# A change to a kernel

A Trainium2 kernel in Tile for eight cores. Each change is traced through the code before it is run; then its result is given, and at the end why.

## The inputs

From the reference program:

~~~python
D_MODEL = 1024
BATCH = 1
SEQ = 512
DEPTH = 1
MIX_WIDTH = D_MODEL
FNET_WIDTH = MIX_WIDTH // 2
FNET_GROUPS = 4
FNET_GROUP_DIM = FNET_WIDTH // FNET_GROUPS
HEAD_DIM = 64
N_Q_HEADS = (MIX_WIDTH - FNET_WIDTH) // HEAD_DIM
N_KV_HEADS = 2
GQA_GROUP = N_Q_HEADS // N_KV_HEADS
ATTN_WIDTH = N_Q_HEADS * HEAD_DIM
KV_WIDTH = N_KV_HEADS * HEAD_DIM
IN_WIDTH = FNET_WIDTH + ATTN_WIDTH + 2 * KV_WIDTH
D_FF = 2752
GRID_W = 64
AXIS_DIM = HEAD_DIM // 2
ROPE_THETA = 10000.0
Q_BLOCK = 128
EPS = 1e-6
kernel_name = "hybrid_fnet_gqa_axial_macaron_encoder"
_drawn_inputs = setup_float32
def setup_float32(seed: int = 0) -> dict:
    key = jax.random.key(0)
    ks = jax.random.split(key, 20)
    D, F = D_MODEL, D_FF
    nrm = lambda k, shape, fan_in: jax.random.normal(k, shape, jnp.float32) * fan_in ** -0.5
    gain = lambda k, n: 1.0 + 0.05 * jax.random.normal(k, (n,), jnp.float32)
    return {
        "x": jax.random.normal(ks[0], (BATCH, SEQ, D), jnp.float32),
        "ffn1_norm": gain(ks[1], D),
        "ffn1_w_gate": nrm(ks[2], (D, F), D),
        "ffn1_w_up": nrm(ks[3], (D, F), D),
        "ffn1_w_down": nrm(ks[4], (F, D), F),
        "mix_norm": gain(ks[5], D),
        "w_in": nrm(ks[6], (D, IN_WIDTH), D),
        "fnet_w": nrm(ks[7], (FNET_GROUPS, FNET_GROUP_DIM, FNET_GROUP_DIM), FNET_GROUP_DIM),
        "fnet_b": 0.02 * jax.random.normal(ks[8], (FNET_GROUPS, FNET_GROUP_DIM), jnp.float32),
        "q_norm": gain(ks[9], HEAD_DIM),
        "k_norm": gain(ks[10], HEAD_DIM),
        "w_out": nrm(ks[11], (MIX_WIDTH, D), MIX_WIDTH),
        "ffn2_norm": gain(ks[12], D),
        "ffn2_w_gate": nrm(ks[13], (D, F), D),
        "ffn2_w_up": nrm(ks[14], (D, F), D),
        "ffn2_w_down": nrm(ks[15], (F, D), F),
        "final_norm": gain(ks[16], D),
    }
def setup_float32(seed=0):
    import zlib
    import numpy as np
    out = dict(_drawn_inputs(seed))
    spreads = {}
    factors = {'fnet_b': 4.642, 'q_norm': 8.0, 'k_norm': 8.0, 'ffn2_norm': 3.19}
    for name, (base, spread) in spreads.items():
        noise = np.random.default_rng([zlib.crc32(name.encode()), seed]).standard_normal(out[name].shape)
        drawn = base * np.exp(spread * noise) if base else spread * noise
        out[name] = __import__('jax').numpy.asarray(drawn.astype(out[name].dtype))
    for name, factor in factors.items():
        out[name] = (out[name] * factor).astype(out[name].dtype)
    return out
def setup_inputs():
    return {k: jnp.asarray(v).astype(jnp.bfloat16) for k, v in setup_float32(0).items()}
~~~

## The kernel

This version passes the check below. Parts that the changes do not touch are left out, as marked.

~~~python
import math
import numpy as np
import ml_dtypes
import concourse.bass as bass
import concourse.tile as tile
from concourse import mybir
BF = mybir.dt.bfloat16
FH = mybir.dt.float16
F32 = mybir.dt.float32
A = mybir.AluOpType
AF = mybir.ActivationFunctionType
AX = mybir.AxisListType
ALL8 = ("core_a", "core_b", "hbm")
GROUPS = [list(range(8))]
EPS = 1e-6
D = 1024
FS = 344
KS = 1.0 / math.sqrt(64 * EPS)
PIECES = [(0, 2), (2, 2), (4, 3), (7, 1)]
FT = [(0, 128), (128, 128), (256, 88)]
def input_shard_spec():
    return {
        "ffn1_w_gate": (None, ALL8),
        "ffn1_w_up": (None, ALL8),
        "ffn1_w_down": (ALL8, None),
        "ffn2_w_gate": (None, ALL8),
        "ffn2_w_up": (None, ALL8),
        "ffn2_w_down": (ALL8, None),
    }
def _tables():
    bf = ml_dtypes.bfloat16
    ident = np.eye(128)
    t = np.arange(512)
    n = np.arange(128)
    R, a, p = n[:, None] // 16, np.arange(4)[None, :], n[:, None] % 16
# ... lines 36 to 47 left out
    rope = np.zeros((8, 128, 2, 64), np.float32)
# ... lines 49 to 54 left out
    prot = np.zeros((128, 128))
# ... lines 56 to 60 left out
    bd = np.kron(np.eye(2), np.ones((64, 64)))
# ... lines 62 to 65 left out
    pm = np.zeros((128, 128), np.float32)
# ... lines 67 to 69 left out
def kernel(tc, ins, outs):
    with tc.manual_schedule():
        _kernel(tc, ins, outs)
def _kernel(tc, ins, outs):
# ... lines 74 to 81 left out
    V, SC, PE = nc.vector, nc.scalar, nc.tensor
    mm = PE.matmul
    with tc.sbuf_pool(name="sb", bufs=1) as sb, tc.sbuf_pool(name="wk", bufs=2) as wk, \
            tc.psum_pool(name="pa", bufs=6) as pa, tc.psum_pool(name="pb", bufs=2) as pbp:
        def PA(shape=(128, 512), dt=F32):
            return pa.tile(list(shape), dt, name="A", tag="A")
        def PB(shape=(128, 512), dt=F32):
            return pbp.tile(list(shape), dt, name="B", tag="B")
        def S(name, shape, dt=BF):
            return sb.tile(list(shape), dt, name=name)
        cb = S("cb", [128, 1008])
        ident, ccT, scT, prot, bd, sel, half = (
            cb[:, 0:128], cb[:, 128:256], cb[:, 256:384], cb[:, 384:512], cb[:, 512:640], cb[:, 640:880], cb[:, 880:1008])
# ... lines 95 to 103 left out
        fw = S("fw", [128, 4, 128])
        csw = S("csw", [128, 4, 128])
        rope = S("rope", [128, 2, 64], F32)
        pm = S("pm", [128, 128], F32)
        gf = S("gf", [128, 128])
        ones = S("ones", [128, 128])
        c_eps = S("c_eps", [128, 2], F32)
        V.memset(ones[:], 1.0)
        V.memset(c_eps[:, 0:1], EPS)
        V.memset(c_eps[:, 1:2], 0.0)
        ceps = S("ceps", [128, 128], F32)
        V.memset(ceps[:], EPS / 128)
        c64 = S("c64", [128, 1])
        V.memset(c64[:], 1.0 / 64)
        od = S("od", [128, 128])
        V.memset(od[:], 1.0 / D)
        xs = xin.rearrange("(j p) d -> p j d", p=128)
        kp = lambda n: ins[n].rearrange("(k p) f -> p k f", p=128)
        g1r, u1r, g2r, u2r = kp("ffn1_w_gate"), kp("ffn1_w_up"), kp("ffn2_w_gate"), kp("ffn2_w_up")
        SC.dma_start(out=cb[:, 0:128], in_=cb_d[:, 0:128])
        SC.dma_start(out=gst1[:], in_=ins["ffn1_norm"].rearrange("(k p) -> k p", p=128))
        SC.dma_start(out=x_sb[:, :, 128:256], in_=xs[:, :, 128:256])
        for nm, r0 in (("mix_norm", 0), ("ffn2_norm", 8)):
            nc.gpsimd.dma_start(out=gst[r0:r0 + 8, :], in_=ins[nm].rearrange("(k p) -> k p", p=128))
        nc.gpsimd.dma_start(out=gst[18:22, :], in_=ins["fnet_b"][:, :])
        for r0, nm in ((16, "q_norm"), (17, "k_norm")):
# ... lines 130 to 132 left out
        def ld(out, in_, after=None):
            i = nc.sync.dma_start(out=out, in_=in_)
            if after is not None:
                tc.add_manual_dep(i.ins, after.ins.name, mybir.DependencyInfo(
                    mybir.DependencyClass.Sync, mybir.DependencyReason.DATA), reason="pace")
        def ldx(q):
            ld(x_sb[:, :, q * 256:(q + 1) * 256], xs[:, :, q * 256:(q + 1) * 256])
        def ldw(q):
            ld(wg1[:, 2 * q:2 * q + 2, :], g1r[:, 2 * q:2 * q + 2, :])
            ld(wu1[:, 2 * q:2 * q + 2, :], u1r[:, 2 * q:2 * q + 2, :])
# ... lines 143 to 164 left out
        def ld_wo1():
            for k in range(4):
                ld(wo[:, k, :], wor[:, k, :])
        def ld_wo2(after):
            for g in range(2):
                for h in range(2):
                    ld(wo[g * 64:g * 64 + 64, 4 + 2 * h:6 + 2 * h, :],
                       ins["w_out"][512 + g * 256 + h * 128:640 + g * 256 + h * 128, :].rearrange("(i p) d -> p i d", p=64),
                       after)
        def ld_w2(q, after):
            ld(wg2[:, 2 * q:2 * q + 2, :], g2r[:, 2 * q:2 * q + 2, :], after)
            ld(wu2[:, 2 * q:2 * q + 2, :], u2r[:, 2 * q:2 * q + 2, :], after)
        def ld_wd2(after):
            ld(pm[:], pm_d[:, :], after)
            ld(wd2[:, 0, :], ins["ffn2_w_down"][0:128, :])
            ld(wd2[:, 1, :], ins["ffn2_w_down"][128:256, :])
            ld(wd2[0:88, 2, :], ins["ffn2_w_down"][256:344, :])
            ld(gf[:], ins["final_norm"].rearrange("(e o f) -> e o f", o=1, f=128).to_broadcast([8, 16, 128]))
        ld_wo1()
        pidv = V.partition_id()
        ysend = [S("ysend%d" % i, [128, 8, n * 64]) for i, (d0, n) in enumerate(PIECES)]
        yrecv = [S("yrecv%d" % i, [128, 8, n * 64]) for i, (d0, n) in enumerate(PIECES)]
        kT = S("kT", [128, 8, 64], FH)
        uv = S("uv", [128, 320])
        uvall = S("uvall", [128, 8, 320])
        hsend = S("hsend", [128, 2, 8, 32])
        hall = S("hall", [128, 2, 2, 8, 128])
        rsend = S("rsend", [128, 2, 32], F32)
# ... lines 193 to 196 left out
        oall = S("oall", [128, 4, 1024])
        def rsqrt(dst, src, scale, bias=None, e=-0.5):
            n = src.shape[0]
            SC.activation(dst, src, AF.Ln, bias=c_eps[0:n, 0:1] if bias is None else bias, scale=scale)
            SC.activation(dst, dst, AF.Exp, scale=e)
        with tc.collective(replica_groups=GROUPS, sems=24,
                           shared_outs=[y[:] for y in yrecv] + [kT[:], uvall[:], hall[:], rall[:], zrecv[:], oall[:]]) as cc:
            sems = iter(cc.sems)
            def exch(dst, src, **kw):
                s = next(sems)
                inc = cc.remote_dma_broadcast_einops(dst, src, remote_sem=s, **kw)
                cc.wait_inc(s, inc, acquire=[dst])
            dm = PB()
            wm = ones[:].unsqueeze(1).to_broadcast([128, 4, 128])
# ... lines 211 to 228 left out
            def up_k(pg, k, rhs, wg, wu):
                for f, (f0, fn) in enumerate(FT):
                    mm(pg[f][0][0:fn, :], wg[:, k, f0:f0 + fn], rhs(k), start=k == 0, stop=False)
                    m = mm(pg[f][1][0:fn, :], wu[:, k, f0:f0 + fn], rhs(k), start=k == 0, stop=False)
                return m
            def up_f(pg, f, rhs, wg, wu, k0, k1=8, last=True):
                f0, fn = FT[f]
                for b, w in ((0, wg), (1, wu)):
                    for k in range(k0, k1):
                        mm(pg[f][b][0:fn, :], w[:, k, f0:f0 + fn], rhs(k), start=False, stop=k == 7)
            def up_evac(pg, f, rb, hT, dt):
                f0, fn = FT[f]
                gr = wk.tile([128, 512], dt, name="gr", tag="gr")
                ur = wk.tile([128, 512], dt, name="ur", tag="ur")
                sg = wk.tile([128, 512], dt, name="sg", tag="sg")
                V.tensor_tensor(gr[0:fn, :], pg[f][0][0:fn, :], rb[0:fn, :], A.mult)
                SC.activation(sg[0:fn, :], gr[0:fn, :], AF.Silu)
                V.tensor_tensor(ur[0:fn, :], pg[f][1][0:fn, :], rb[0:fn, :], A.mult)
                V.tensor_tensor(hT[0:fn, f, :], ur[0:fn, :], sg[0:fn, :], A.mult)
# ... lines 248 to 252 left out
            for k in range(5):
                up_k(pg, k, rhs1, wg1, wu1)
                xtr(k + 2)
                if k in (1, 2):
                    j = 2 * (k - 1)
                    jk = wk.tile([128, 1024], BF, name="junk", tag="junk")
                    SC.activation(jk[:], x_sb[:, j, :], AF.Square, accum_out=ss[:, j:j + 1])
                    jk = wk.tile([128, 1024], BF, name="junk", tag="junk")
# ... lines 261 to 286 left out
            for f in range(3):
                up_evac(pg, f, rb1, hT1, FH)
                if f == 0:
                    V.tensor_copy(gt[:], gp[:])
            SC.preload_act_table_set("natural_log_exp_and_others")
            def dn(yp, dc, f, start, stop):
                f0, fn = FT[f]
                mm(yp[:], wd1[0:fn, f, dc * 128:(dc + 1) * 128], hT1[0:fn, f, :], start=start, stop=stop)
            def yevac(yp, dc):
                pc = [i for i, (d0, n) in enumerate(PIECES) if d0 <= dc < d0 + n][0]
                d0, n = PIECES[pc]
                c = dc - d0
                yv = yp[:].rearrange("p (s t) -> p s t", s=8)
                dst = ysend[pc][:, :, c * 64:c * 64 + 64]
                if dc == 7:
                    V.tensor_copy(dst[:, 0:4, :], yv[:, 0:4, :])
                    i = SC.copy(dst[:, 4:8, :], yv[:, 4:8, :])
                else:
                    i = V.tensor_copy(dst, yv) if dc % 2 == 0 else SC.copy(dst, yv)
                if c == n - 1:
                    exch(yrecv[pc][:], ysend[pc][:], rearrange="R P S F -> S P R F")
                return i
            NY = 5
# ... lines 310 to 313 left out
            for dc in range(NY):
                dn(yps[dc], dc, 2, False, True)
                yevac(yps[dc], dc)
            xoT = S("xoT", [128, 8, 64])
            rxo, rx2 = S("rxo", [128, 64], F32), S("rx2", [128, 64], F32)
            pq, pk = S("pq", [128, 128], FH), S("pk", [128, 128], FH)
            idf = S("idf", [128, 128], F32)
            V.tensor_copy(idf[:], ident)
            V.tensor_copy(rxo[:], rb1[:, bass.ds(pidv * 64, 64)])
            V.tensor_tensor(rx2[:], rxo[:], rxo[:], A.mult)
            for dc in range(NY, 8):
                yp = PA()
                for f in range(3):
                    dn(yp, dc, f, f == 0, f == 2)
                lasty = yevac(yp, dc)
            xop = PB((128, 512), BF)
            for k in range(8):
                PE.transpose(xop[:, k * 64:(k + 1) * 64], xo[:, k * 128:(k + 1) * 128], ident[0:64, 0:64])
            V.tensor_copy(xoT[:], xop[:].rearrange("p (k t) -> p k t", k=8))
            gx = S("gx", [128, 8, 64], F32)
            V.tensor_tensor(gx[:], gm.unsqueeze(2).to_broadcast([128, 8, 64]), rxo[:].unsqueeze(1).to_broadcast([128, 8, 64]), A.mult)
            ld_wo2(lasty)
            x1b = S("x1b", [128, 8, 64], FH)
            xr = S("xr", [128, 8, 64], FH)
            sq = S("sq", [128, 8, 64])
            x1f = S("x1f", [128, 8, 64], F32)
            bcn = lambda ap, n: ap.unsqueeze(1).to_broadcast([128, n, 64])
            def xsum(pc):
                d0, n = PIECES[pc]
                sl = slice(d0, d0 + n)
                xp3 = PB((128, n, 64)) if pc < 2 else PA((128, n, 64))
                xp = xp3[:].rearrange("p k t -> p (k t)")
                for r in range(8):
                    mm(xp, half, yrecv[pc][:, r, :], start=r == 0, stop=False)
                mm(xp, ident, xoT[:, sl, :].rearrange("p k t -> p (k t)"), start=False, stop=True)
                V.tensor_tensor(x1b[:, sl, :], xp3[:], gx[:, sl, :], A.mult)
                SC.copy(x1f[:, sl, :], xp3[:])
                return xp3
            def xsq(pc, xp3):
                d0, n = PIECES[pc]
                sl = slice(d0, d0 + n)
                V.tensor_tensor(xr[:, sl, :], xp3[:], bcn(rxo[:], n), A.mult)
                nc.gpsimd.tensor_tensor(sq[:, sl, :], xr[:, sl, :], xr[:, sl, :], A.mult)
            def umm(k, parts):
                for p in parts:
                    for g in range(2):
                        ph = slice(g * 64, g * 64 + 64)
                        if p == "k":
                            mm(kp[ph, :], win[:, k, 1024 + g * 64:1088 + g * 64], x1b[:, k, :], start=k == 0, stop=k == 7)
                        elif p == "v":
                            mm(uvp[ph, 256:320], x1b[:, k, :], win[:, k, 1152 + g * 64:1216 + g * 64], start=k == 0, stop=False)
                        elif p == "u":
                            mm(uvp[ph, 0:256], x1b[:, k, :], win[:, k, g * 256:g * 256 + 256], start=False, stop=k == 7)
                    if p == "q":
                        for i in range(4):
                            for g in range(2):
                                ph = slice(g * 64, g * 64 + 64)
                                mm(qkp[ph, i, :], win[:, k, 512 + g * 256 + i * 64:576 + g * 256 + i * 64], x1b[:, k, :],
                                   start=k == 0 and i == 0, stop=k == 7 and i == 3)
            for pc in range(2):
                xsq(pc, xsum(pc))
            m1, m2 = S("m1", [128, 4, 128]), S("m2", [128, 4, 128])
            for tab, m in ((ccT, m1), (scT, m2)):
                fwp = PA()
                mm(fwp[:], tab, fw[:].rearrange("p g d -> p (g d)"))
                SC.copy(m[:], fwp[:].rearrange("p (g d) -> p g d", g=4))
            xl = [xsum(pc) for pc in (2, 3)]
            xsq(2, xl[0])
            xsq(3, xl[1])
            V.tensor_scalar(gq[:], gt[:, 16:17], 0.125, None, A.mult)
            V.tensor_scalar(pk[:], prot, gk, None, A.mult)
            V.tensor_scalar(pq[:], prot, gq[:], None, A.mult)
            kp, qkp, uvp = PA((128, 64)), PA((128, 4, 64)), PA((128, 320))
            for k in range(8):
                umm(k, "k")
            k16, ksq, kc = S("k16", [128, 64], FH), S("ksq", [128, 64]), S("kc", [128, 64], FH)
            q16, qsT = S("q16", [128, 4, 64], FH), S("qsT", [128, 2, 4, 32])
            t1, t2 = S("t1", [128, 4, 64], F32), S("t2", [128, 4, 64], F32)
            tk1, tk2 = S("tk1", [128, 64], F32), S("tk2", [128, 64], F32)
            er, swk = S("er", [128, 2, 2, 32]), S("swk", [128, 64], F32)
            rc, swq = S("rc", [128, 1], F32), S("swq", [128, 4], F32)
            qT = S("qT", [128, 2, 4, 32], FH)
            ht = lambda ap: ap.rearrange("p (h t) -> p h t", h=2)
            iht = lambda ap: ap.rearrange("p i (h t) -> p i h t", h=2)
            kk, qq = kp[:], qkp[:]
            rpk, spk = PA((128, 64)), PA((128, 64))
            ssb, ssc = PB((128, 64)), PB((128, 1))
            SC.activation(ksq[:], kk, AF.Square, scale=KS)
            SC.activation(k16[:], kk, AF.Copy)
            umm(0, "q")
            umm(1, "q")
            for ps, last in ((spk, False), (ssb, True)):
                mm(ps[:], ceps[:], rx2[:], start=True, stop=False)
                for k in range(8):
                    mm(ps[:], od[:], sq[:, k, :], start=False, stop=last and k == 7)
                if not last:
                    mm(ps[:], bd, ksq[:], start=False, stop=True)
                    mm(rpk[:], pk[:], k16[:])
            for k in range(2, 8):
                umm(k, "q")
            for k in range(8):
                for g in range(2):
                    ph = slice(g * 64, g * 64 + 64)
                    if k == 0:
                        mm(ssc[ph, :], rx2[:], ceps[:, 0:1], start=True, stop=False)
                    mm(ssc[ph, :], sq[:, k, :], od[:, 0:1], start=False, stop=k == 7)
            for k in range(3):
                umm(k, "vu")
            V.scalar_tensor_tensor(tk1[:], kk, gk, rope[:, 0, :], A.mult, A.mult)
            rsqrt(swk[:], spk[:], EPS, bias=c_eps[:, 1:2])
            V.tensor_tensor(tk2[:], rpk[:], rope[:, 1, :], A.mult)
            V.tensor_tensor(tk1[:], tk1[:], tk2[:], A.add)
            SC.activation(q16[:], qq, AF.Copy)
            rpq = PA((128, 4, 64))
            mm(rpq[:], pq[:], q16[:])
            V.tensor_tensor(kc[:], tk1[:], swk[:], A.mult)
            exch(kT[:], kc[:], repeat="R p f -> S p R f")
            V.scalar_tensor_tensor(t1[:], qq, gq[:], bcn(rope[:, 0, :], 4), A.mult, A.mult)
            SC.activation(qsT[:].rearrange("p h i t -> p i h t"), iht(qq), AF.Square, scale=KS)
            SC.activation(er[:], ht(ssb[:]).unsqueeze(2).to_broadcast([128, 2, 2, 32]), AF.Copy)
            V.tensor_tensor(t2[:], rpq[:], bcn(rope[:, 1, :], 4), A.mult)
            V.tensor_tensor(qT[:].rearrange("p h i t -> p i h t"), iht(t1[:]), iht(t2[:]), A.add)
            for k in range(3, 8):
                umm(k, "vu")
            rsqrt(rc[:], ssc[:], 1.0, bias=c_eps[:, 1:2])
            sq4 = PB((128, 4))
            for h in range(2):
                for ip in range(2):
                    t = 2 * h + ip
                    for g in range(2):
                        ph = slice(g * 64, g * 64 + 64)
                        mm(sq4[ph, t:t + 1], qsT[ph, h, 2 * ip:2 * ip + 2, :].rearrange("p i t -> p (i t)"), ones[ph, 0:1], start=True, stop=False)
                        mm(sq4[ph, t:t + 1], er[ph, h, :, :].rearrange("p i t -> p (i t)"), c64[ph, :], start=False, stop=True)
            uvi = SC.activation(uv[:], uvp[:], AF.Copy, scale=rc[:])
            exch(uvall[:], uv[:], repeat="R (a p) f -> S (R p) a f", sizes={"a": 8})
            rsqrt(swq[:], sq4[:], EPS, bias=c_eps[:, 1:2])
            xps = [PA((128, 8, 32)) for _ in range(2)]
            catT = S("catT", [128, 2, 8, 32])
            nm, sm = S("nm", [128, 4], F32), S("sm", [128, 4], F32)
            st = {}
            def resid(h):
                mm(xps[h][:], idf[:], x1f[:, :, h * 32:h * 32 + 32], start=True, stop=False)
            def score(t):
                scp = PA()
                for g in range(2):
                    ph = slice(g * 64, g * 64 + 64)
                    m0 = mm(scp[ph, :], qT[ph, t // 2, 2 * (t % 2):2 * (t % 2) + 2, :].rearrange("p i t -> p (i t)"),
                            kT[ph, :, :].rearrange("p r (a t) -> p a r t", a=4))
                st[t] = scp
                return m0
            def smax(t):
                V.reduce_max(nm[:, t:t + 1], st[t][:], axis=AX.X)
                V.tensor_scalar(nm[:, t:t + 1], nm[:, t:t + 1], swq[:, t:t + 1], -1.0, A.mult, A.mult)
            def sexp(t):
                pr = S("pr%d" % t, [128, 4, 128])
                SC.activation(pr[:].rearrange("q a p -> q (a p)"), st[t][:], AF.Exp, bias=nm[:, t:t + 1], scale=swq[:, t:t + 1],
                              accum_out=sm[:, t:t + 1])
                st[t] = pr
            def rd(t):
                V.reciprocal(sm[:, t:t + 1], sm[:, t:t + 1])
                dr = S("dr%d" % t, [128, 128])
                V.tensor_scalar(dr[:], ident, sm[:, t:t + 1], None, A.mult)
                st[t] = st[t], dr
            def ptrans(t):
                ptp = PA((128, 4, 128))
                for a in range(4):
                    mm(ptp[:, a, :], st[t][0][:, a, :], st[t][1][:])
                st[t] = ptp
            def ptev(t, eng):
                pt = S("pt%d" % t, [128, 4, 128])
                if eng is V:
                    V.tensor_copy(pt[:], st[t][:])
                else:
                    SC.copy(pt[:], st[t][:])
                st[t] = pt
            def pv(t):
                op = PA((128, 64))
                for a in range(4):
                    for g in range(2):
                        mm(op[g * 64:g * 64 + 64, :], uvall[:, 4 * g + a, 256:320], st[t][:, a, g * 64:g * 64 + 64], start=a == 0, stop=a == 3)
                st[t] = op
            def cat(t, eng):
                dst = catT[:, t // 2, 4 + 2 * (t % 2):6 + 2 * (t % 2), :].rearrange("p i t -> p (i t)")
                if eng is V:
                    V.tensor_copy(dst, st[t][:])
                else:
                    SC.copy(dst, st[t][:])
            def wout(h, cs, last=False):
                for c in cs:
                    for dc in range(8):
                        mm(xps[h][:, dc, :], wo[:, c, dc * 128:(dc + 1) * 128], catT[:, h, c, :], start=False,
                           stop=last and c == cs[-1] and dc == 7)
            sq2 = S("sq2", [128, 2, 8, 32])
            x2b = S("x2b", [128, 4, 8, 16])
            rb2 = S("rb2", [128, 512], F32)
            def hs(h, c):
                sl = slice(4 * c, 4 * c + 4)
                V.tensor_tensor(hsend[:, h, sl, :], xps[h][:, sl, :], g2[:, sl].unsqueeze(2).to_broadcast([128, 4, 32]), A.mult)
                exch(hall[:, h, c, :, :], hsend[:, h, sl, :].rearrange("p k t -> p (k t)"), repeat="R p f -> S p R f")
            def rsend_(h):
                SC.activation(sq2[:, h, :, :], xps[h][:], AF.Square)
                ss2 = PB((128, 32))
                for c in range(8):
                    mm(ss2[:], ones[:], sq2[:, h, c, :], start=c == 0, stop=c == 7)
                rsqrt(rsend[:, h, :], ss2[:], 1.0 / D)
                exch(rall[:, h, :, :], rsend[:, h, :], repeat="R p f -> S p R f")
            def x2copy(h):
                V.tensor_copy(x2b[:, 2 * h:2 * h + 2, :, :], xps[h][:].rearrange("p k (j t) -> p j k t", j=2))
            def rbcopy(h):
                V.tensor_copy(rb2[:, h * 256:h * 256 + 256].rearrange("p (j r t) -> p j r t", j=2, r=8),
                              rall[:, h, :, :].rearrange("p r (j t) -> p j r t", j=2))
            for t in range(4):
                score(t)
            for q in range(4):
                ld_w2(q, uvi)
            resid(0)
            resid(1)
            smax(0)
            sexp(0)
            smax(1)
            sexp(1)
            up = PB((128, 4, 128))
            smax(2)
            rd(0)
            ptrans(0)
            ptev(0, V)
            sexp(2)
            rd(1)
            ptrans(1)
            for g in range(4):
                for a in range(4):
                    mm(up[:, g, :], uvall[:, (g // 2) * 4 + a, (g % 2) * 128:(g % 2) * 128 + 128], csw[:, a, :], start=a == 0, stop=a == 3)
            ut = S("ut", [128, 4, 128])
            smax(3)
            ptev(1, V)
            SC.copy(ut[:], up[:])
            pv(0)
            cat(0, SC)
            pv(1)
            cat(1, SC)
            sexp(3)
            rd(2)
            wout(0, (4, 5, 6, 7))
            fp = PB((128, 4, 64))
            for g in range(4):
                mm(fp[:, g, :], m1[:, g, :], ut[:, g, 0:64], start=True, stop=False)
                mm(fp[:, g, :], m2[:, g, :], ut[:, g, 64:128], start=False, stop=True)
            V.tensor_tensor(catT[:, :, 0:4, :].rearrange("p h g t -> p g h t"), iht(fp[:]),
                            fb.unsqueeze(2).unsqueeze(3).to_broadcast([128, 4, 2, 32]), A.add)
            ptrans(2)
            wout(0, (0, 1, 2, 3), True)
            ptev(2, SC)
            rd(3)
            hs(0, 0)
            hs(0, 1)
            ptrans(3)
            pv(2)
            rsend_(0)
            cat(2, SC)
            ptev(3, V)
            wout(1, (0, 1, 2, 3, 4, 5))
            pv(3)
            cat(3, V)
            wout(1, (6, 7), True)
            hs(1, 0)
            hs(1, 1)
            rsend_(1)
            SC.preload_act_table_set("silu_and_others")
            x2copy(0)
            x2copy(1)
            rbcopy(0)
            hT2 = S("hT2", [128, 3, 512])
            def up2(pg, h, f, k):
                f0, fn = FT[f]
                rhs = hall[:, h, k // 4, :, (k % 4) * 32:(k % 4) * 32 + 32].rearrange("p r (j t) -> p j r t", j=2)
                for b, w in ((0, wg2), (1, wu2)):
                    m = mm(pg[f][0:fn, b, :], w[:, k, f0:f0 + fn], rhs, start=k == 0 and b == 0, stop=k == 7 and b == 1)
                return m
            gus, sgs = {}, {}
            def ev2a(pg, h, f):
                f0, fn = FT[f]
                gu = gus[f] = S("gu%d%d" % (h, f), [128, 2, 256])
                sg = sgs[f] = S("sg%d%d" % (h, f), [128, 256])
                V.tensor_tensor(gu[0:fn, :, :], pg[f][0:fn, :, :],
                                rb2[0:fn, h * 256:h * 256 + 256].unsqueeze(1).to_broadcast([fn, 2, 256]), A.mult)
                SC.activation(sg[0:fn, :], gu[0:fn, 0, :], AF.Silu)
            def ev2b(h, f):
                fn = FT[f][1]
                V.tensor_tensor(hT2[0:fn, f, h * 256:h * 256 + 256], gus[f][0:fn, 1, :], sgs[f][0:fn, :], A.mult)
            def dz(zp, j, h, f):
                f0, fn = FT[f]
                mm(zp[:], hT2[0:fn, f, j * 128:(j + 1) * 128], wd2[0:fn, f, h * 512:(h + 1) * 512], start=f == 0, stop=f == 2)
            def zevac(zp, j, h):
                cs = slice(h * 512, h * 512 + 512)
                if h == 0:
                    V.tensor_copy(zsend[:, j, cs], zp[:])
                else:
                    SC.activation(zsend[:, j, cs], zp[:], AF.Copy)
                if j == 3:
                    exch(zrecv[:, j, cs], zsend[:, j, cs], rearrange="R (S p) f -> S (R p) f")
                elif h:
                    exch(zrecv[:, j, :], zsend[:, j, :], rearrange="R (S p) f -> S (R p) f")
            ssq, rf = S("ssq", [128, 4], F32), S("rf", [128, 4], F32)
            fx = {}
            def fsum(j):
                xp = fx[j] = PA((128, 128))
                mm(xp[:], x2b[:, j, :, :].rearrange("p e t -> p (e t)"), ident, start=True, stop=False)
                for e in range(8):
                    mm(xp[:], sel[:, (7 - e) * 16:(7 - e) * 16 + 128], zrecv[:, j, e * 128:(e + 1) * 128], start=False, stop=e == 7)
                jk = wk.tile([128, 128], BF, name="jk", tag="jk")
                SC.activation(jk[:], xp[:], AF.Square, accum_out=ssq[:, j:j + 1])
            def final(j):
                rq = PB((128, 1))
                mm(rq[:], pm[:], ssq[:, j:j + 1])
                rsqrt(rf[:, j:j + 1], rq[:], 1.0 / D)
                V.scalar_tensor_tensor(osend[:, j, :], fx[j][:], rf[:, j:j + 1], gf[:], A.mult, A.mult)
                orow = out.rearrange("(r j p) d -> j r p d", r=8, j=4)[j]
                if j < 3:
                    exch(oall[:, j, :], osend[:, j, :], repeat="R (e p) f -> S (R p) (e f)", sizes={"e": 8})
                    nc.sync.dma_start(out=orow, in_=oall[:, j, :])
                else:
                    for h in range(2):
                        cs = slice(h * 512, h * 512 + 512)
                        exch(oall[:, j, cs], osend[h * 64:h * 64 + 64, j, :], repeat="R (e p) f -> S (R p) (e f)", sizes={"e": 4})
                        (nc.sync if h == 0 else SC).dma_start(out=orow[:, :, cs], in_=oall[:, j, cs])
            pgA = [PA((128, 2, 256)) for _ in FT]
            for k in range(5):
                for f in range(3):
                    u0 = up2(pgA, 0, f, k)
                if k == 3:
                    ld_wd2(u0)
            for f in range(3):
                for k in range(5, 8):
# ... lines 647 to 656 left out
            for j in range(2):
                for h in range(2):
                    zp = PA()
                    for f in range(3):
                        dz(zp, j, h, f)
                    zevac(zp, j, h)
            for f in range(3):
                for k in range(5, 8):
                    up2(pgB, 1, f, k)
                ev2a(pgB, 1, f)
                if f:
                    ev2b(1, f - 1)
            ev2b(1, 2)
            SC.preload_act_table_set("natural_log_exp_and_others")
            zps = {}
            for j in range(2, 4):
                for h in range(2):
                    zps[j, h] = PA()
                    for f in range(2):
                        dz(zps[j, h], j, h, f)
            fsum(0)
            for j in range(2, 4):
                for h in range(2):
                    dz(zps[j, h], j, h, 2)
                    zevac(zps[j, h], j, h)
            final(0)
            fsum(1)
            final(1)
            fsum(2)
            final(2)
            fsum(3)
            final(3)
~~~

## The check

Each version is built for the chip and then run in the instruction-level simulator with its race detector on. The run must end, and the outputs must be finite and agree with the reference within bounds. A version can fail by a data race, a semaphore race, a deadlock, NaN or inf, wrong values, a read of memory that it has not written, or a refusal by the build. The simulator fills memory that was never written with NaN and refuses most reads of bytes that still belong to an earlier tile. Tile gives a tile its slot at its first write; tiles of one tag take their slots in the order in which the code first writes them, while other ready work may be reordered; a deadlock over slots is found when the kernel is built.

## Change 1, to the kernel above

~~~diff
--- before.py
+++ after.py
@@ -15,7 +15,7 @@
 EPS = 1e-6
 D = 1024
 FS = 344
-KS = 1.0 / math.sqrt(64 * EPS)
+KS = 0.125
 PIECES = [(0, 2), (2, 2), (4, 3), (7, 1)]
 FT = [(0, 128), (128, 128), (256, 88)]
 def input_shard_spec():
@@ -112,9 +112,8 @@
         V.memset(c_eps[:, 0:1], EPS)
         V.memset(c_eps[:, 1:2], 0.0)
         ceps = S("ceps", [128, 128], F32)
-        V.memset(ceps[:], EPS / 128)
-        c64 = S("c64", [128, 1])
-        V.memset(c64[:], 1.0 / 64)
+        V.memset(ceps[:], EPS * EPS / 128)
+        nid = S("nid", [128, 128])
         od = S("od", [128, 128])
         V.memset(od[:], 1.0 / D)
         xs = xin.rearrange("(j p) d -> p j d", p=128)
@@ -288,6 +287,12 @@
                 up_evac(pg, f, rb1, hT1, FH)
                 if f == 0:
                     V.tensor_copy(gt[:], gp[:])
+            rxo, rx2 = S("rxo", [128, 64], F32), S("rx2", [128, 64], F32)
+            pq, pk = S("pq", [128, 128], FH), S("pk", [128, 128], FH)
+            idf = S("idf", [128, 128], F32)
+            gx = S("gx", [128, 8, 64], F32)
+            V.tensor_copy(rxo[:], rb1[:, bass.ds(pidv * 64, 64)])
+            V.tensor_tensor(gx[:], gm.unsqueeze(2).to_broadcast([128, 8, 64]), rxo[:].unsqueeze(1).to_broadcast([128, 8, 64]), A.mult)
             SC.preload_act_table_set("natural_log_exp_and_others")
             def dn(yp, dc, f, start, stop):
                 f0, fn = FT[f]
@@ -315,12 +320,12 @@
                 dn(yps[dc], dc, 2, False, True)
                 yevac(yps[dc], dc)
             xoT = S("xoT", [128, 8, 64])
-            rxo, rx2 = S("rxo", [128, 64], F32), S("rx2", [128, 64], F32)
-            pq, pk = S("pq", [128, 128], FH), S("pk", [128, 128], FH)
-            idf = S("idf", [128, 128], F32)
             V.tensor_copy(idf[:], ident)
-            V.tensor_copy(rxo[:], rb1[:, bass.ds(pidv * 64, 64)])
+            V.tensor_scalar(nid[:], ident, -1.0, None, A.mult)
             V.tensor_tensor(rx2[:], rxo[:], rxo[:], A.mult)
+            V.tensor_scalar(gq[:], gt[:, 16:17], 0.125, None, A.mult)
+            V.tensor_scalar(pk[:], prot, gk, None, A.mult)
+            V.tensor_scalar(pq[:], prot, gq[:], None, A.mult)
             for dc in range(NY, 8):
                 yp = PA()
                 for f in range(3):
@@ -330,8 +335,6 @@
             for k in range(8):
                 PE.transpose(xop[:, k * 64:(k + 1) * 64], xo[:, k * 128:(k + 1) * 128], ident[0:64, 0:64])
             V.tensor_copy(xoT[:], xop[:].rearrange("p (k t) -> p k t", k=8))
-            gx = S("gx", [128, 8, 64], F32)
-            V.tensor_tensor(gx[:], gm.unsqueeze(2).to_broadcast([128, 8, 64]), rxo[:].unsqueeze(1).to_broadcast([128, 8, 64]), A.mult)
             ld_wo2(lasty)
             x1b = S("x1b", [128, 8, 64], FH)
             xr = S("xr", [128, 8, 64], FH)
@@ -353,7 +356,7 @@
                 d0, n = PIECES[pc]
                 sl = slice(d0, d0 + n)
                 V.tensor_tensor(xr[:, sl, :], xp3[:], bcn(rxo[:], n), A.mult)
-                nc.gpsimd.tensor_tensor(sq[:, sl, :], xr[:, sl, :], xr[:, sl, :], A.mult)
+                SC.activation(sq[:, sl, :], xr[:, sl, :], AF.Square, scale=math.sqrt(EPS))
             def umm(k, parts):
                 for p in parts:
                     for g in range(2):
@@ -372,26 +375,16 @@
                                    start=k == 0 and i == 0, stop=k == 7 and i == 3)
             for pc in range(2):
                 xsq(pc, xsum(pc))
-            m1, m2 = S("m1", [128, 4, 128]), S("m2", [128, 4, 128])
-            for tab, m in ((ccT, m1), (scT, m2)):
-                fwp = PA()
-                mm(fwp[:], tab, fw[:].rearrange("p g d -> p (g d)"))
-                SC.copy(m[:], fwp[:].rearrange("p (g d) -> p g d", g=4))
             xl = [xsum(pc) for pc in (2, 3)]
-            xsq(2, xl[0])
-            xsq(3, xl[1])
-            V.tensor_scalar(gq[:], gt[:, 16:17], 0.125, None, A.mult)
-            V.tensor_scalar(pk[:], prot, gk, None, A.mult)
-            V.tensor_scalar(pq[:], prot, gq[:], None, A.mult)
             kp, qkp, uvp = PA((128, 64)), PA((128, 4, 64)), PA((128, 320))
             for k in range(8):
                 umm(k, "k")
             k16, ksq, kc = S("k16", [128, 64], FH), S("ksq", [128, 64]), S("kc", [128, 64], FH)
-            q16, qsT = S("q16", [128, 4, 64], FH), S("qsT", [128, 2, 4, 32])
+            q16, qsT = S("q16", [128, 4, 64], FH), S("qsT", [128, 4, 64])
             t1, t2 = S("t1", [128, 4, 64], F32), S("t2", [128, 4, 64], F32)
             tk1, tk2 = S("tk1", [128, 64], F32), S("tk2", [128, 64], F32)
-            er, swk = S("er", [128, 2, 2, 32]), S("swk", [128, 64], F32)
-            rc, swq = S("rc", [128, 1], F32), S("swq", [128, 4], F32)
+            er, swk = S("er", [128, 64]), S("swk", [128, 64], F32)
+            rc, swq = S("rc", [128, 1], F32), S("swq", [128, 4, 64], F32)
             qT = S("qT", [128, 2, 4, 32], FH)
             ht = lambda ap: ap.rearrange("p (h t) -> p h t", h=2)
             iht = lambda ap: ap.rearrange("p i (h t) -> p i h t", h=2)
@@ -400,56 +393,58 @@
             ssb, ssc = PB((128, 64)), PB((128, 1))
             SC.activation(ksq[:], kk, AF.Square, scale=KS)
             SC.activation(k16[:], kk, AF.Copy)
-            umm(0, "q")
-            umm(1, "q")
-            for ps, last in ((spk, False), (ssb, True)):
-                mm(ps[:], ceps[:], rx2[:], start=True, stop=False)
-                for k in range(8):
-                    mm(ps[:], od[:], sq[:, k, :], start=False, stop=last and k == 7)
-                if not last:
-                    mm(ps[:], bd, ksq[:], start=False, stop=True)
-                    mm(rpk[:], pk[:], k16[:])
+            xsq(2, xl[0])
+            xsq(3, xl[1])
+            for k in range(2):
+                umm(k, "q")
+            mm(spk[:], ceps[:], rx2[:], start=True, stop=False)
+            for k in range(4):
+                mm(spk[:], od[:], sq[:, k, :], start=False, stop=False)
+            mm(spk[:], bd, ksq[:], start=False, stop=False)
+            mm(rpk[:], pk[:], k16[:])
+            for k in range(4, 8):
+                mm(spk[:], od[:], sq[:, k, :], start=False, stop=k == 7)
             for k in range(2, 8):
                 umm(k, "q")
+            mm(ssb[:], ceps[:], rx2[:], start=True, stop=False)
+            for k in range(8):
+                mm(ssb[:], od[:], sq[:, k, :], start=False, stop=k == 7)
+            V.scalar_tensor_tensor(tk1[:], kk, gk, rope[:, 0, :], A.mult, A.mult)
+            V.tensor_tensor(tk2[:], rpk[:], rope[:, 1, :], A.mult)
+            gate = V.tensor_tensor(tk1[:], tk1[:], tk2[:], A.add)
+            rsqrt(swk[:], spk[:], 1.0, bias=c_eps[:, 1:2])
+            V.tensor_tensor(kc[:], tk1[:], swk[:], A.mult)
+            exch(kT[:], kc[:], repeat="R p f -> S p R f")
+            for q in range(2):
+                ld_w2(q, gate)
+            SC.activation(qsT[:], qq, AF.Square, scale=KS)
+            SC.activation(q16[:], qq, AF.Copy)
+            SC.activation(er[:], ssb[:], AF.Copy)
+            umm(0, "vu")
+            umm(1, "vu")
+            spq, rpq = PA((128, 4, 64)), PA((128, 4, 64))
+            mm(spq[:], bd, qsT[:], start=True, stop=False)
+            mm(rpq[:], pq[:], q16[:])
+            mm(spq[:], ident, bcn(er[:], 4), start=False, stop=True)
+            V.scalar_tensor_tensor(t1[:], qq, gq[:], bcn(rope[:, 0, :], 4), A.mult, A.mult)
+            rsqrt(swq[:], spq[:], 1.0, bias=c_eps[:, 1:2])
+            V.tensor_tensor(t2[:], rpq[:], bcn(rope[:, 1, :], 4), A.mult)
+            V.tensor_tensor(t1[:], t1[:], t2[:], A.add)
+            V.tensor_tensor(qT[:].rearrange("p h i t -> p i h t"), iht(t1[:]), iht(swq[:]), A.mult)
             for k in range(8):
                 for g in range(2):
                     ph = slice(g * 64, g * 64 + 64)
                     if k == 0:
                         mm(ssc[ph, :], rx2[:], ceps[:, 0:1], start=True, stop=False)
                     mm(ssc[ph, :], sq[:, k, :], od[:, 0:1], start=False, stop=k == 7)
-            for k in range(3):
+            for k in range(2, 8):
                 umm(k, "vu")
-            V.scalar_tensor_tensor(tk1[:], kk, gk, rope[:, 0, :], A.mult, A.mult)
-            rsqrt(swk[:], spk[:], EPS, bias=c_eps[:, 1:2])
-            V.tensor_tensor(tk2[:], rpk[:], rope[:, 1, :], A.mult)
-            V.tensor_tensor(tk1[:], tk1[:], tk2[:], A.add)
-            SC.activation(q16[:], qq, AF.Copy)
-            rpq = PA((128, 4, 64))
-            mm(rpq[:], pq[:], q16[:])
-            V.tensor_tensor(kc[:], tk1[:], swk[:], A.mult)
-            exch(kT[:], kc[:], repeat="R p f -> S p R f")
-            V.scalar_tensor_tensor(t1[:], qq, gq[:], bcn(rope[:, 0, :], 4), A.mult, A.mult)
-            SC.activation(qsT[:].rearrange("p h i t -> p i h t"), iht(qq), AF.Square, scale=KS)
-            SC.activation(er[:], ht(ssb[:]).unsqueeze(2).to_broadcast([128, 2, 2, 32]), AF.Copy)
-            V.tensor_tensor(t2[:], rpq[:], bcn(rope[:, 1, :], 4), A.mult)
-            V.tensor_tensor(qT[:].rearrange("p h i t -> p i h t"), iht(t1[:]), iht(t2[:]), A.add)
-            for k in range(3, 8):
-                umm(k, "vu")
-            rsqrt(rc[:], ssc[:], 1.0, bias=c_eps[:, 1:2])
-            sq4 = PB((128, 4))
-            for h in range(2):
-                for ip in range(2):
-                    t = 2 * h + ip
-                    for g in range(2):
-                        ph = slice(g * 64, g * 64 + 64)
-                        mm(sq4[ph, t:t + 1], qsT[ph, h, 2 * ip:2 * ip + 2, :].rearrange("p i t -> p (i t)"), ones[ph, 0:1], start=True, stop=False)
-                        mm(sq4[ph, t:t + 1], er[ph, h, :, :].rearrange("p i t -> p (i t)"), c64[ph, :], start=False, stop=True)
+            rsqrt(rc[:], ssc[:], 1.0 / EPS, bias=c_eps[:, 1:2])
             uvi = SC.activation(uv[:], uvp[:], AF.Copy, scale=rc[:])
             exch(uvall[:], uv[:], repeat="R (a p) f -> S (R p) a f", sizes={"a": 8})
-            rsqrt(swq[:], sq4[:], EPS, bias=c_eps[:, 1:2])
             xps = [PA((128, 8, 32)) for _ in range(2)]
             catT = S("catT", [128, 2, 8, 32])
-            nm, sm = S("nm", [128, 4], F32), S("sm", [128, 4], F32)
+            mx = S("mx", [128, 4], F32)
             st = {}
             def resid(h):
                 mm(xps[h][:], idf[:], x1f[:, :, h * 32:h * 32 + 32], start=True, stop=False)
@@ -462,42 +457,35 @@
                 st[t] = scp
                 return m0
             def smax(t):
-                V.reduce_max(nm[:, t:t + 1], st[t][:], axis=AX.X)
-                V.tensor_scalar(nm[:, t:t + 1], nm[:, t:t + 1], swq[:, t:t + 1], -1.0, A.mult, A.mult)
+                V.reduce_max(mx[:, t:t + 1], st[t][:], axis=AX.X)
+                stp = PA((128, 4, 128))
+                for a in range(4):
+                    for g in range(2):
+                        ph = slice(g * 64, g * 64 + 64)
+                        mm(stp[:, a, g * 64:g * 64 + 64], kT[ph, :, a * 16:a * 16 + 16],
+                           qT[ph, t // 2, 2 * (t % 2):2 * (t % 2) + 2, :].rearrange("p i t -> p (i t)"),
+                           start=a == 0 and g == 0, stop=False)
+                dg = S("mdg%d" % t, [128, 128])
+                V.tensor_scalar(dg[:], nid[:], mx[:, t:t + 1], None, A.mult)
+                mm(stp[:].rearrange("p a q -> p (a q)"), ones[:], dg[:].unsqueeze(1).to_broadcast([128, 4, 128]), start=False, stop=True)
+                st[t] = stp
             def sexp(t):
-                pr = S("pr%d" % t, [128, 4, 128])
-                SC.activation(pr[:].rearrange("q a p -> q (a p)"), st[t][:], AF.Exp, bias=nm[:, t:t + 1], scale=swq[:, t:t + 1],
-                              accum_out=sm[:, t:t + 1])
-                st[t] = pr
-            def rd(t):
-                V.reciprocal(sm[:, t:t + 1], sm[:, t:t + 1])
-                dr = S("dr%d" % t, [128, 128])
-                V.tensor_scalar(dr[:], ident, sm[:, t:t + 1], None, A.mult)
-                st[t] = st[t], dr
-            def ptrans(t):
-                ptp = PA((128, 4, 128))
-                for a in range(4):
-                    mm(ptp[:, a, :], st[t][0][:, a, :], st[t][1][:])
-                st[t] = ptp
-            def ptev(t, eng):
                 pt = S("pt%d" % t, [128, 4, 128])
-                if eng is V:
-                    V.tensor_copy(pt[:], st[t][:])
-                else:
-                    SC.copy(pt[:], st[t][:])
+                SC.activation(pt[:], st[t][:], AF.Exp)
                 st[t] = pt
             def pv(t):
-                op = PA((128, 64))
+                op = PA((128, 2, 64))
                 for a in range(4):
                     for g in range(2):
-                        mm(op[g * 64:g * 64 + 64, :], uvall[:, 4 * g + a, 256:320], st[t][:, a, g * 64:g * 64 + 64], start=a == 0, stop=a == 3)
+                        ph = slice(g * 64, g * 64 + 64)
+                        mm(op[ph, 1, :], ones[:, 0:64], st[t][:, a, ph], start=a == 0, stop=False)
+                        mm(op[ph, 0, :], uvall[:, 4 * g + a, 256:320], st[t][:, a, ph], start=False, stop=a == 3)
                 st[t] = op
-            def cat(t, eng):
-                dst = catT[:, t // 2, 4 + 2 * (t % 2):6 + 2 * (t % 2), :].rearrange("p i t -> p (i t)")
-                if eng is V:
-                    V.tensor_copy(dst, st[t][:])
-                else:
-                    SC.copy(dst, st[t][:])
+            def norm(t):
+                rs = S("rs%d" % t, [128, 64], F32)
+                V.reciprocal(rs[:], st[t][:, 1, :])
+                V.tensor_tensor(catT[:, t // 2, 4 + 2 * (t % 2):6 + 2 * (t % 2), :].rearrange("p i t -> p (i t)"),
+                                st[t][:, 0, :], rs[:], A.mult)
             def wout(h, cs, last=False):
                 for c in cs:
                     for dc in range(8):
@@ -511,74 +499,66 @@
                 V.tensor_tensor(hsend[:, h, sl, :], xps[h][:, sl, :], g2[:, sl].unsqueeze(2).to_broadcast([128, 4, 32]), A.mult)
                 exch(hall[:, h, c, :, :], hsend[:, h, sl, :].rearrange("p k t -> p (k t)"), repeat="R p f -> S p R f")
             def rsend_(h):
-                SC.activation(sq2[:, h, :, :], xps[h][:], AF.Square)
+                SC.activation(sq2[:, h, :, :], xps[h][:], AF.Square, scale=1.0 / 32)
                 ss2 = PB((128, 32))
                 for c in range(8):
                     mm(ss2[:], ones[:], sq2[:, h, c, :], start=c == 0, stop=c == 7)
-                rsqrt(rsend[:, h, :], ss2[:], 1.0 / D)
+                rsqrt(rsend[:, h, :], ss2[:], 1.0)
                 exch(rall[:, h, :, :], rsend[:, h, :], repeat="R p f -> S p R f")
             def x2copy(h):
                 V.tensor_copy(x2b[:, 2 * h:2 * h + 2, :, :], xps[h][:].rearrange("p k (j t) -> p j k t", j=2))
             def rbcopy(h):
                 V.tensor_copy(rb2[:, h * 256:h * 256 + 256].rearrange("p (j r t) -> p j r t", j=2, r=8),
                               rall[:, h, :, :].rearrange("p r (j t) -> p j r t", j=2))
+            m1, m2 = S("m1", [128, 4, 128]), S("m2", [128, 4, 128])
             for t in range(4):
                 score(t)
-            for q in range(4):
+            for tab, m in ((ccT, m1), (scT, m2)):
+                fwp = PB()
+                mm(fwp[:], tab, fw[:].rearrange("p g d -> p (g d)"))
+                SC.copy(m[:], fwp[:].rearrange("p (g d) -> p g d", g=4))
+            for q in range(2, 4):
                 ld_w2(q, uvi)
-            resid(0)
-            resid(1)
             smax(0)
             sexp(0)
             smax(1)
             sexp(1)
+            resid(0)
+            resid(1)
+            smax(2)
+            sexp(2)
             up = PB((128, 4, 128))
-            smax(2)
-            rd(0)
-            ptrans(0)
-            ptev(0, V)
-            sexp(2)
-            rd(1)
-            ptrans(1)
             for g in range(4):
                 for a in range(4):
                     mm(up[:, g, :], uvall[:, (g // 2) * 4 + a, (g % 2) * 128:(g % 2) * 128 + 128], csw[:, a, :], start=a == 0, stop=a == 3)
             ut = S("ut", [128, 4, 128])
+            pv(0)
             smax(3)
-            ptev(1, V)
-            SC.copy(ut[:], up[:])
-            pv(0)
-            cat(0, SC)
+            SC.copy(ut[:, 0:2, :], up[:, 0:2, :])
+            V.tensor_copy(ut[:, 2:4, :], up[:, 2:4, :])
+            sexp(3)
+            norm(0)
             pv(1)
-            cat(1, SC)
-            sexp(3)
-            rd(2)
-            wout(0, (4, 5, 6, 7))
+            norm(1)
             fp = PB((128, 4, 64))
             for g in range(4):
                 mm(fp[:, g, :], m1[:, g, :], ut[:, g, 0:64], start=True, stop=False)
                 mm(fp[:, g, :], m2[:, g, :], ut[:, g, 64:128], start=False, stop=True)
             V.tensor_tensor(catT[:, :, 0:4, :].rearrange("p h g t -> p g h t"), iht(fp[:]),
                             fb.unsqueeze(2).unsqueeze(3).to_broadcast([128, 4, 2, 32]), A.add)
-            ptrans(2)
+            wout(0, (4, 5, 6, 7))
+            pv(2)
+            norm(2)
             wout(0, (0, 1, 2, 3), True)
-            ptev(2, SC)
-            rd(3)
             hs(0, 0)
             hs(0, 1)
-            ptrans(3)
-            pv(2)
-            rsend_(0)
-            cat(2, SC)
-            ptev(3, V)
             wout(1, (0, 1, 2, 3, 4, 5))
             pv(3)
-            cat(3, V)
+            norm(3)
             wout(1, (6, 7), True)
             hs(1, 0)
             hs(1, 1)
-            rsend_(1)
-            SC.preload_act_table_set("silu_and_others")
+            rsend_(0)
             x2copy(0)
             x2copy(1)
             rbcopy(0)
@@ -621,11 +601,14 @@
                 for e in range(8):
                     mm(xp[:], sel[:, (7 - e) * 16:(7 - e) * 16 + 128], zrecv[:, j, e * 128:(e + 1) * 128], start=False, stop=e == 7)
                 jk = wk.tile([128, 128], BF, name="jk", tag="jk")
-                SC.activation(jk[:], xp[:], AF.Square, accum_out=ssq[:, j:j + 1])
+                SC.activation(jk[:], xp[:], AF.Square, scale=1.0 / 32, accum_out=ssq[:, j:j + 1])
+            rqs = {}
+            def rqf(j):
+                rqs[j] = PB((128, 1))
+                mm(rqs[j][:], pm[:], ssq[:, j:j + 1])
             def final(j):
-                rq = PB((128, 1))
-                mm(rq[:], pm[:], ssq[:, j:j + 1])
-                rsqrt(rf[:, j:j + 1], rq[:], 1.0 / D)
+                SC.activation(rf[:, j:j + 1], rqs[j][:], AF.Sqrt, bias=c_eps[:, 0:1])
+                V.reciprocal(rf[:, j:j + 1], rf[:, j:j + 1])
                 V.scalar_tensor_tensor(osend[:, j, :], fx[j][:], rf[:, j:j + 1], gf[:], A.mult, A.mult)
                 orow = out.rearrange("(r j p) d -> j r p d", r=8, j=4)[j]
                 if j < 3:
@@ -640,6 +623,9 @@
             for k in range(5):
                 for f in range(3):
                     u0 = up2(pgA, 0, f, k)
+                if k == 0:
+                    rsend_(1)
+                    SC.preload_act_table_set("silu_and_others")
                 if k == 3:
                     ld_wd2(u0)
             for f in range(3):
@@ -663,26 +649,35 @@
             for f in range(3):
                 for k in range(5, 8):
                     up2(pgB, 1, f, k)
+                if f == 2:
+                    fsum(0)
                 ev2a(pgB, 1, f)
                 if f:
                     ev2b(1, f - 1)
+            SC.preload_act_table_set("sqrt_and_others")
             ev2b(1, 2)
-            SC.preload_act_table_set("natural_log_exp_and_others")
             zps = {}
-            for j in range(2, 4):
+            def dzj(j, f):
                 for h in range(2):
-                    zps[j, h] = PA()
-                    for f in range(2):
-                        dz(zps[j, h], j, h, f)
-            fsum(0)
-            for j in range(2, 4):
-                for h in range(2):
-                    dz(zps[j, h], j, h, 2)
-                    zevac(zps[j, h], j, h)
+                    if f == 0:
+                        zps[j, h] = PA()
+                    dz(zps[j, h], j, h, f)
+                    if f == 2:
+                        zevac(zps[j, h], j, h)
+            dzj(2, 0)
+            rqf(0)
+            dzj(2, 1)
             final(0)
+            dzj(3, 0)
+            dzj(2, 2)
+            dzj(3, 1)
+            dzj(3, 2)
             fsum(1)
+            rqf(1)
             final(1)
             fsum(2)
+            rqf(2)
+            fsum(3)
             final(2)
-            fsum(3)
+            rqf(3)
             final(3)
~~~

### Trace

1. The diff, hunk by hunk.
 - `KS` becomes 0.125, `ceps` becomes EPS²/128, `c64` goes, `nid` arrives.
 - `rxo`, `rx2`, `pq`, `pk`, `idf`, `gx` are declared earlier; `rxo`, `gx`, `gq`, `pk`, `pq` are written earlier.
 - `sq` moves from GpSimd to ScalarE Square with scale sqrt(EPS); `m1`/`m2` move after the scores and into tag B.
 - q/k: `spk` is split, `spq` (tag A) replaces `sq4` (tag B), `qsT`, `er`, `swq` change shape, `qT` is normalised, and two `ld_w2` wait on `gate`.
 - Attention: `smax` builds a transposed score tile `stp` (tag A) and `mdg`; `pr`, `dr` and the transposes go; `pv` writes two halves of `op`; `norm` replaces `cat`.
 - `rsend_(1)` moves into the up-projection; the final norm uses Sqrt plus reciprocal; `fsum`, `rqf`, `dzj` are reordered.

2. Are the rescaled norms equal to the old ones? Old k: EPS·(EPS·rx2 + mean xr² + Σk²/(64·EPS)). New: `ceps` over 128 partitions gives EPS²·rx2, `sq` with `od` gives EPS·mean xr², and `ksq` gives Σk²/64. The sums match. `rsqrt(rc[:], ssc[:], 1.0 / EPS` undoes the factor for v. EPS² is representable in fp32. `spk` has one start, and its stop is now at k=7. Equal.

3. Query side. `spq` is `bd`·(q/8)² plus `ident`·`er` repeated over 4, which is mean q² plus the epsilon term. `gq` already carries 0.125, so `qT` is rope(q)·0.125·swq, as softmax's scale gave before. The start clears the bank and the second matmul covers the same 256 columns. `rpq` between them is in another tile. This closes.

4. Moved reads: `rxo` reads `rb1`, which `up_evac` already reads; `gx` follows `V.tensor_copy(gt[:], gp[:])`, as do `gq`, `pk`, `pq`, if `gm` and `gk` are views of `gt` (their lines are left out). `nid` is written from `ident` long before `smax`.

5. Tag A slots (6) around q/k. First writes: xl0, xl1, kp, qkp, spk, rpk, then uvp, spq, rpq. By uvp, `xsq(2, xl[0])` and `xsq(3, xl[1])` have been issued, so xl0 and xl1 give slots 7 and 8. rpq takes kp's slot after `ksq`, `k16` and `tk1`. None of those reads waits on rpq, so there is no cycle.

6. Slots in attention: scores 0–3 take four, stp0 and stp1 the other two. xps0 and xps1 take score0 and score1 after their `reduce_max`. stp2 takes score2 or stp0, op0 another, stp3 another. Each release is earlier work. Tag B: ssb, ssc, fwp, fwp, up, fp, ss2, ss2, rqs; each has its reader before the tile two later. No slot deadlock.

7. Late slots: when pgA is first written, xps0 and xps1 may still live, so five. At the end fx0 plus two zps, then two more, make five of six. `rqs` alternates over two slots, with rqs1 read by `final(1)` before rqs3. `fsum(0)` waits for zrecv sent before it. The number of `exch` calls is unchanged.

8. Index check of `stp`. Score rows are g·64 + (i t); columns are (a, r, t). `kT[ph, :, a * 16:a * 16 + 16]` gives 128 stationary columns (r, t), so `stp[:, a, g*64...]` is the transpose with the key order that `pt` had. `ones`ᵀ·`dg` adds −mx[q] to every row. `dg` is bf16, but the rounded shift is common to all keys of a query and cancels against the sum in `op[ph, 1, :]`. Values are right in arithmetic.

9. Bits in `stp`: only a=0, g=0 has start, over all 128 partitions, clearing the bank. The other seven blocks find clear bits and overwrite, and the 512-column matmul adds. In `op`, start is on `op[ph, 1, :]` at a=0 per g, and `op[ph, 0, :]` then overwrites its clear columns. Bits are sound.

10. Which array tiles write `stp`? For g=0, `kT[0:64]` and `qT[0:64]` have K=64 at rows 0–63. For g=1 they start at partition 64, rows 64–127. Both output `stp[:, a, ...]`, all 128 partitions of one 2 KiB bank. Trip a=0: g=0 writes columns 0–63, g=1 columns 64–127. Trip a=3: 384–447 and 448–511. So two different row tiles write the same bank and the same four quadrants back to back.

11. Does anything order them? They share only the PE queue. The Trainium skill's PSUM page says that different row tiles may not access one bank at the same time and that software must synchronise them; from 4 fp32 columns up, the measured outcome is a collision error. Its TensorE page says that matmuls on distinct row groups run concurrently, starting about 4 ns apart. Here each writes 64 columns. Tile gives two TensorE instructions queue order only and names row tiles into one bank as its exception. Nothing else stands between the two `mm` calls.

12. Did the earlier code have this pattern? `score` writes `scp[ph, :]` and `sq4[ph, ...]` wrote its own half too, so row tile and output quadrants moved together. `pv` has K=128 and `umm` K=128. The new `stp` output is `[:, ...]` instead of `[ph, ...]`, so the quadrants are no longer separate.

13. Remaining places: `norm` has one PSUM input per instruction. Square scaled by 1/32 gives means for `rsqrt(rsend[...], ss2[:], 1.0)` and for Sqrt with bias EPS. The Silu of f=2 precedes the `sqrt_and_others` preload. `rsend_(1)` precedes the silu preload, so table sets stay ordered. These close.

14. Weighing: arithmetic, slots and written bits hold. The one fault is in `smax`: g=0 and g=1 matmuls of different row tiles into one bank, unordered, in every t and a. The forecast is a PSUM bank conflict; what remains open is whether the race detector tracks row tiles.

Verdict before the run: it fails with a data race (chance of passing: 35 in 100).

### Result

The version was refused by the build.

~~~text
AssertionError: matmul: the stationary operand (lhsT) lowers to [[512, 64], [64, 8], [1, 16]], which must be a [K, M] pattern with exactly one free dimension (got 3 dims including the partition dim); slice or rearrange lhsT so its free dims merge (the compiler back end: "RHS AP can only have one free dimension")
~~~

## Trying a fix

The message concerns a stationary operand, 64 partitions with step 512, then [64, 8] and [1, 16]. `kT` has 8 × 64 = 512 columns per partition, and `kT[ph, :, a * 16:a * 16 + 16]` in `smax` takes runs of 16 with step 64. Since 64 is not 16, the two free dims cannot merge. `score` passed because that view of `kT` was the moving operand; the change made it stationary. Step 8 checked only the key order. A repair can store the keys in (a, r, t) order, 128 columns in a row, here by one copy into `kTa`. No other printed stationary operand has this slip. Steps 10 and 11 name a second hazard on the same `mm`: two row tiles, one bank. A zero-padded `qz`, block-diagonal in g, makes it one K=128 matmul per a.

~~~diff
--- before.py
+++ after.py
@@ -115,4 +115,6 @@
         V.memset(ceps[:], EPS * EPS / 128)
         nid = S("nid", [128, 128])
+        qz = S("qz", [128, 4, 128], FH)
+        V.memset(qz[:], 0.0)
         od = S("od", [128, 128])
         V.memset(od[:], 1.0 / D)
@@ -461,9 +463,5 @@
                 stp = PA((128, 4, 128))
                 for a in range(4):
-                    for g in range(2):
-                        ph = slice(g * 64, g * 64 + 64)
-                        mm(stp[:, a, g * 64:g * 64 + 64], kT[ph, :, a * 16:a * 16 + 16],
-                           qT[ph, t // 2, 2 * (t % 2):2 * (t % 2) + 2, :].rearrange("p i t -> p (i t)"),
-                           start=a == 0 and g == 0, stop=False)
+                    mm(stp[:, a, :], kTa[:, a, :], qz[:, t, :], start=a == 0, stop=False)
                 dg = S("mdg%d" % t, [128, 128])
                 V.tensor_scalar(dg[:], nid[:], mx[:, t:t + 1], None, A.mult)
@@ -512,4 +510,10 @@
                               rall[:, h, :, :].rearrange("p r (j t) -> p j r t", j=2))
             m1, m2 = S("m1", [128, 4, 128]), S("m2", [128, 4, 128])
+            for g in range(2):
+                ph = slice(g * 64, g * 64 + 64)
+                V.tensor_copy(qz[ph, :, g * 64:g * 64 + 64],
+                              qT[ph, :, :, :].rearrange("p h i t -> p (h i t)").rearrange("p (u q) -> p u q", u=4))
+            kTa = S("kTa", [128, 4, 128], FH)
+            V.tensor_copy(kTa[:].rearrange("p a (r t) -> p a r t", r=8), kT[:].rearrange("p r (a t) -> p a r t", a=4))
             for t in range(4):
                 score(t)
~~~

`kTa[:, a, :]` has one free dim of 128. The zero blocks of `qz` keep the other group's keys out of each sum, and a=0 alone clears the bank. The two tiles add 2 KiB per partition, less than the 5 KiB that the removed `pr` and `dr` tiles took. The copy of `kT` waits for the exchange, as the scores do, so it adds no cycle. The build stopped early, so a later fault of this large change may still show. Chance of passing: 71 in 100.

The patched version passed the check.

The run confirms that `kTa` and `qz` together pass the check; it was not run on a chip. The patch cures the fault. It gives up having the matmuls into `stp` read the exchanged keys directly, while `score` still does: two copies of `qT` and one of `kT` now precede `smax(0)` on VectorE. `kTa` is the part that answers the build's message; no run tested it without `qz`. "Step 8 checked only the key order" is false: it also counted "128 stationary columns" and followed the shift by `mx`.

## Why change 1 failed

The build's message itself gives the deciding rule: a stationary operand must have exactly one free dimension. Two free dims of more than one element each merge into one only where the outer step equals the inner step times the inner count.

Before the change two things protected these lines. The split of the keys into a, r and t was read only by `score`, as the moving operand. The stationary operand there, two adjacent i of `qT` with 32 tokens each, merges into 64 columns.

On a chip. The build refuses this version, so no program exists and nothing reaches a chip.

The trace in hindsight. Step 8 went wrong. It says "`kT[ph, :, a * 16:a * 16 + 16]` gives 128 stationary columns (r, t)". The count, 8·16, is right, but that the two dims form one run was assumed. `score` still reads `kT` as its moving operand; the new line in `smax` reads it as a stationary operand as well, and no step checked that its free dims merge into one in that new role.

Steps 10, 11 and 14 rested the forecast on two row tiles in one bank of `stp`. The code of the change does send g=0 and g=1 there, and the Trainium skill's PSUM and TensorE pages support the hazard, but the build stopped first, so no run bears on it. Step 14's "The one fault" is false: the same two matmuls also carry the stationary pattern that the build refused. The patched version has neither: each matmul into `stp` reads all 128 rows of `kTa` and `qz`, and the following `ones[:]` matmul uses all 128 rows too.

To carry over. When a change adds or alters the stationary operand of a matmul without a DoubleRow `perf_mode`, as where a tile that was only a moving operand takes that role, write out its lowered step and count pairs from the tile's declaration, and check that the free dims merge into one: leaving out dims of one element, each outer step must equal the inner step times the inner count.
